# A change to a kernel

A Trainium2 kernel in raw Bass. Each change is traced through the code before it is run; then its result is given, and at the end why.

## The inputs

From the reference program:

~~~python
D_MODEL = 1024
BATCH = 1
SEQ = 512
DEPTH = 2
N_MIXERS = 2
N_GLA_LAYERS = (DEPTH + 1) // 2
N_SWA_LAYERS = DEPTH // 2
GLA_HEADS = 4
GLA_DK = D_MODEL // 2
GLA_DV = D_MODEL
GLA_HK = GLA_DK // GLA_HEADS
GLA_HV = GLA_DV // GLA_HEADS
GLA_GATE_RANK = 16
GLA_GATE_NORMALIZER = 16.0
GLA_CHUNK = 64
GLA_IN = 2 * GLA_DK + 2 * GLA_DV + GLA_GATE_RANK
SWA_HEAD_DIM = 64
SWA_Q_HEADS = D_MODEL // SWA_HEAD_DIM
SWA_GROUP = 8
SWA_KV_HEADS = SWA_Q_HEADS // SWA_GROUP
SWA_WINDOW = 128
SWA_BLOCK = SWA_WINDOW
SWA_IN = (SWA_Q_HEADS + 2 * SWA_KV_HEADS) * SWA_HEAD_DIM
D_FF = 4 * D_MODEL
NORM_EPS = 1e-6
POOL_WINDOWS = (2, 4, 8, 16)
POOL_GROUP = D_MODEL // 8
POOL_WIDTH = POOL_GROUP * len(POOL_WINDOWS)
SSM_D_INNER = D_MODEL
SSM_HEAD_DIM = 64
SSM_HEADS = SSM_D_INNER // SSM_HEAD_DIM
SSM_GROUPS = 2
SSM_STATE = 128
SSM_CONV = 4
SSM_CHUNK = 128
SSM_CONV_DIM = SSM_D_INNER + 2 * SSM_GROUPS * SSM_STATE
EVEN_IN = POOL_WIDTH + SSM_D_INNER + SSM_CONV_DIM + SSM_HEADS
def setup_inputs(seed=0):
    out = dict(first_inputs(seed))
    for name, value in second_inputs(seed + 1).items():
        if name != "x":
            out[name + "_2"] = value
    return out
def setup_inputs(seed=0):
    import zlib
    import numpy as np
    out = dict(_drawn_inputs(seed))
    spreads = {}
    factors = {'gla_b_gate_up': 8.0,
     'swa_sinks': 7.274,
     'pool_scale_2': 3.714,
     'conv_b_2': 8.0,
     'd_skip_2': 8.0,
     'ssm_norm_w_2': 4.522,
     'q_norm_w_2': 8.0,
     'kv_norm_w_2': 5.023,
     'fgate_b_2': 29.944}
    for name, (base, spread) in spreads.items():
        noise = np.random.default_rng([zlib.crc32(name.encode()), seed]).standard_normal(out[name].shape)
        drawn = base * np.exp(spread * noise) if base else spread * noise
        out[name] = __import__('jax').numpy.asarray(drawn.astype(out[name].dtype))
    for name, factor in factors.items():
        out[name] = (out[name] * factor).astype(out[name].dtype)
    return out
~~~

## The kernel

This version passes the check below. Parts that the changes do not touch are left out, as marked.

~~~python
import itertools
from contextlib import ExitStack
from dataclasses import dataclass
import numpy as np
import concourse.bass as bass
from concourse import mybir
F32 = mybir.dt.float32
F32R = mybir.dt.float32r
U32 = mybir.dt.uint32
BF16 = mybir.dt.bfloat16
ALU = mybir.AluOpType
ACT = mybir.ActivationFunctionType
AX = mybir.AxisListType.X
P = 128
T = 512
NT = 4
# ... lines 17 to 26 left out
V_MIXPRE, V_MLPPRE, V_BQ, V_BK, V_PSC, V_CW, V_CB, V_SN, V_QN, V_KN = 0, 16, 32, 40, 42, 46, 94, 106, 114, 118
NV = 120
R_BG, R_GN, R_BV, R_SINK, R_DTB, R_ALOG, R_DSK, R_FB = 0, 512, 768, 896, 912, 928, 944, 960
NR_ = 968
def shape_constants():
# ... lines 32 to 51 left out
    rope = np.zeros((P, 2 * T + P), np.float32)
# ... lines 53 to 59 left out
class Sig:
    def __init__(self, sem):
        self.sem, self.n, self.at = sem, 0, {}
    def tick(self, *key, by=1):
        self.n += by
        if key:
            self.at[key] = self.n
        return by
    def name(self, *key):
        self.at[key] = self.n
class Waits:
    def __init__(self, e, counted):
        self.e, self.counted, self.passed = e, counted, {}
    def wait_ge(self, sig, *key):
        value = sig.n if not key else sig.at[key] if self.counted else sig.at.get(key, 0)
        if self.passed.get(sig, 0) < value:
            self.passed[sig] = value
            self.e.wait_ge(sig.sem, value)
# ... lines 78 to 83 left out
def program(nc, d, out):
    with ExitStack() as ctx:
        base = [(nc.sbuf_base + 31) // 32 * 32]
        end = nc.sbuf_top
        def at(name, off, shape, dt=F32):
            return nc.alloc_sbuf_tensor_at(name, shape, dt, offset=off)
        def sb(name, shape, dt=F32):
# ... lines 91 to 97 left out
        ah_off = base[0]
        AH = sb("AH", [P, 8, T], F32R)
        al_off = base[0]
        AL = sb("AL", [P, 8, T], F32R)
# ... lines 102 to 105 left out
        VC = sb("VC", [P, NV])
        ROWS = sb("ROWS", [P, NR_])
        ST = sb("ST", [P, 256])
        JUNK = sb("JUNK", [P, D])
        SM = sb("SM", [P, 3, 4, 8])
# ... lines 111 to 122 left out
        PS = [ctx.enter_context(nc.psum_tensor(f"PS{i}", [P, 512], F32)) for i in range(8)]
# ... lines 124 to 155 left out
        sQ = take("Q", [P, 16, T], F32R)
        sKH = take("KH", [P, 2, T], F32R)
        sKL = take("KL", [P, 2, T], F32R)
        sV = take("V", [P, NT, P])
        sS = take("S", [P, 6, 512])
        sPT = take("PT", [P, 4, 512])
# ... lines 162 to 187 left out
        oMQ = take("MQ", [96, 8, T])
# ... lines 189 to 195 stand in the diff
        take = region("og_", gb_off, gb_end)
        oS = take("S", [P, 4, 512])
        oPT = take("PT", [P, 2, 512])
        mm = Sig(ctx.enter_context(nc.semaphore("matmul_done")))
        sc = Sig(ctx.enter_context(nc.semaphore("scalar_done")))
        ve = Sig(ctx.enter_context(nc.semaphore("vector_done")))
        po = Sig(ctx.enter_context(nc.semaphore("pool_done")))
# ... lines 203 to 210 left out
        BA, BB = [0, 1, 2, 3], [4, 5, 6, 7]
        AHL = [(AH[:, k, :], AL[:, k, :]) for k in range(8)]
        stream = []
        first = {}
        def cols(w, c0, n):
            return lambda kc: [(0, n, w[kc * P:(kc + 1) * P, c0:c0 + n])]
        def row(ap, n):
            return ap.rearrange("(o n) -> o n", o=1).broadcast_to((P, n))
        def vcol(c):
            return VC[:, c:c + 1]
# ... lines 221 to 244 left out
        def weight_hi(e, w, i):
# ... lines 246 to 252 left out
        def weight_lo(e, w, i):
# ... lines 254 to 259 left out
        def weight_steps(put, e, w, name, nk, k0=0):
            for kc in range(k0, nk):
                put(e, w, first[name] + kc + NS)
                yield kc
        def gemm(e, w, name, kind, src, nk, xs, banks, ready, held, mw=P, head=None, tail=0):
# ... lines 265 to 268 left out
            def three(kc, m, cs=slice(0, T)):
                s, n, (xh, xl), b = (i0 + kc) % NS, width(i0 + kc), xs[kc], banks[m]
                last, start = kc == nk - 1, kc == 0 and cs.start == 0
                free = head is not None
# ... lines 273 to 280 left out
                ts = slice(m * P, (m + 1) * P)
# ... lines 282 to 318 left out
                        q.then_inc(mm.sem, mm.tick("done", name, m))
# ... lines 320 to 334 left out
                        q.then_inc(mm.sem, mm.tick("done", name, m))
# ... lines 336 to 339 left out
        def run(steps):
            for _ in steps:
                pass
# ... lines 343 to 353 left out
        def act_feat(e, w, name, half, banks, gain, free, js=range(4)):
# ... lines 355 to 368 left out
        def dve_feat(e, w, name, half, banks, gain, free, js=range(4)):
# ... lines 370 to 386 left out
        def feats(name):
            return lambda kc, half: [(ve, "feat", name, half, kc)]
# ... lines 389 to 402 left out
        def pe_rms_close(e, w, name, wsrc, nk, xs, ready, held, evict="sum", head=None):
# ... lines 404 to 421 left out
        def dve_put(e, w, name, t, cg, b, other, w_row, wtok):
# ... lines 423 to 429 left out
            ap, at = other(t, cg)
# ... lines 431 to 456 left out
        def act_rms_close(e, w, name, nk, other, gain, normed, free, head=None):
# ... lines 458 to 477 left out
        def dve_rms_close(e, w, name, other, w_row, wtok, gain, normed, free, head=None):
# ... lines 479 to 528 left out
        def pe_ln_close(e, w, name, wsrc, nk, xs, ready, held, b0, b1):
            steps = gemm(e, w, name + ".0", "T", wsrc(0), nk, xs, b0, ready, held)
# ... lines 531 to 546 left out
            e.bn_stats(bn(t, cg), o).then_inc(ve.sem, ve.tick("stats", name, t, cg))
# ... lines 548 to 562 left out
        def dve_ln_close(e, w, name, b0, b1, scale, g, b_, gtok, free, last=False):
# ... lines 564 to 576 left out
        def act_ln_close(e, w, name, nk, b1, free, last=False):
# ... lines 578 to 645 left out
                            sc.sem, sc.tick("part", name, t, cg))
# ... lines 647 to 757 left out
                            ve.sem, ve.tick("part", name, t, cg))
# ... lines 759 to 786 left out
        def pe_gla(e, w, held):
# ... lines 788 to 845 left out
            def scores(t):
                ts, b = slice(t * P, (t + 1) * P), gB[0]
                w.wait_ge(*held[b])
                w.wait_ge(po, "qdec", 3)
                w.wait_ge(ve, "kinv", 3)
                for h in range(4):
                    q = e.matmul(PS[b][:, h * P:(h + 1) * P], gKI[:, h, ts], gQ[:, h, ts], start=True, stop=True)
                q.then_inc(mm.sem, mm.tick("att", t))
                held[b] = (ve, "att", t)
# ... lines 855 to 945 left out
                        e.activation(gKI[:, t, :], gKI[:, t, :], ACT.Exp, scale=-1.0).then_inc(sc.sem, sc.tick("exp", t))
# ... lines 947 to 1000 left out
        def dve_gla(e, w):
# ... lines 1002 to 1049 left out
            def scores(t):
                w.wait_ge(mm, "att", t)
                w.wait_ge(po, "zero")
                if t > 1:
                    w.wait_ge(mm, "gout", t - 2)
                e.copy_predicated(gAT[:, t % 2, :, :], trib_u, PS[gB[0]][:, :].rearrange("p (h c) -> p h c", h=4)).then_inc(
                    ve.sem, ve.tick("att", t))
# ... lines 1057 to 1133 left out
        class Group:
# ... lines 1135 to 1141 left out
            scale: float = 1.0
            sink: object = None
# ... lines 1144 to 1151 stand in the diff
                    for c in range(0, 4, H):
                        self.pairs.append((G, c, H))
                    self.last.append(len(self.pairs) - 1)
                self.n = len(self.pairs)
            def ends(self, u):
                return self.groups[self.last.index(u)] if u in self.last else None
            def scores(self, u, par):
                G, c, H = self.pairs[u]
                return self.S[2 * (u % 3) + par][:, 0:H * G.W]
# ... lines 1161 to 1166 stand in the diff
            def stat(self, u, k, par):
                G, c, H = self.pairs[u]
# ... lines 1169 to 1180 stand in the diff
                    w.wait_ge(sc, "masks")
                    for i in range(H):
                        for par in range(2):
                            G.score(e, w, PS[b + par][:, i * W:(i + 1) * W], 2 * (c + i) + par, i == 0)
# ... lines 1185 to 1189 left out
                    for par in range(2):
                        for i in range(H):
                            q = e.matmul(PS[b + par][:, i * W + m0:(i + 1) * W], MB[:, 2 * P:3 * P],
                                         MB[:, 2 * P - W + m0:2 * P], start=False, stop=True, skip_group_check=True)
                        q.then_inc(mm.sem, mm.tick("score", name, u, par))
                        held[b + par] = (sc, "exp", name, u, par)
                v = u - 2
# ... lines 1197 to 1219 stand in the diff
                        for kb in range(nk):
                            for par in range(2):
                                o = PS[b][64 * par:64 * par + 64, (c + i) * P:(c + i + per) * P]
                                q = e.matmul(o.rearrange("p (h n) -> p h n", h=per), G.v(2 * (c + i) + par, kb),
                                             p4[par][:, i:i + per, kb, :], start=kb == 0, stop=kb == nk - 1,
                                             skip_group_check=True)
# ... lines 1226 to 1254 stand in the diff
                        if u >= 3:
                            w.wait_ge(mm, "turned", name, u - 3, par)
                        for i in range(H):
                            h = 2 * (c + i) + par
                            e.activation(S[:, i * W:(i + 1) * W], PS[b + par][:, i * W:(i + 1) * W], ACT.Exp,
                                         bias=SM[:, gs, 1, h:h + 1], scale=G.scale,
                                         accum_out=SM[:, gs, 2, h:h + 1]).then_inc(sc.sem, sc.tick("exp", name, u, par))
# ... lines 1262 to 1283 stand in the diff
                        if G.sink is not None:
                            e.tensor_reduce(A.stat(u, 0, par), src, AX, ALU.max).then_inc(ve.sem, ve.tick("max", name, u))
                        else:
                            e.tensor_reduce(A.stat(u, 1, par), src, AX, ALU.max, negate=True).then_inc(
                                ve.sem, ve.tick("negmax", name, u, par))
                    if G.sink is not None:
                        hl = slice(G.sink + 2 * c, G.sink + 2 * c + 2 * H)
                        w.wait_ge(ve, "max", name, u)
                        w.wait_ge(ve, "nsink")
# ... lines 1293 to 1327 stand in the diff
            k0 = max(0, t - 1)
            def score(e, w, o, h, first):
                w.wait_ge(ve, "swa.k", 1)
                q, ks = sQ[:, 8 * kv + h, t * P:(t + 1) * P], slice(k0 * P, k0 * P + W)
# ... lines 1332 to 1339 stand in the diff
            run(gemm(e, w, "swa.q0", "F", cols(sw, 0, 512), 8, AHL, BB, feats("mlp0"), held,
# ... lines 1341 to 1360 stand in the diff
            return GB[:, 2, cg * 512:(cg + 1) * 512], (ld["gains1"], 0)
# ... lines 1362 to 1369 stand in the diff
                    for z in range(2):
# ... lines 1371 to 1411 stand in the diff
            e.activation(t1, z, ACT.Abs).then_inc(sc.sem, sc.tick(name, "abs"))
            w.wait_ge(sc, name, "abs")
            e.activation(t1, t1, ACT.Exp, scale=-1.0).then_inc(sc.sem, sc.tick(name, "exp"))
            w.wait_ge(ve, name, "rest")
            e.activation(ln, u, ACT.Ln).then_inc(sc.sem, sc.tick(name, "ln"))
        def dve_log1p(e, w, name, t1, u, dd, ln):
            w.wait_ge(sc, name, "exp")
            e.tensor_scalar(u, t1, 1.0, None, ALU.add).then_inc(ve.sem, ve.tick())
            w.wait_ge(ve)
            e.tensor_scalar(dd, u, -1.0, None, ALU.add).then_inc(ve.sem, ve.tick())
            w.wait_ge(ve)
            e.tensor_tensor(dd, t1, dd, ALU.subtract).then_inc(ve.sem, ve.tick(name, "rest"))
            w.wait_ge(sc, name, "ln")
            e.reciprocal(u, u).then_inc(ve.sem, ve.tick())
# ... lines 1426 to 1434 left out
        DT = [a.rearrange("p (t e) -> p t e", t=NT) for a in DTF]
# ... lines 1436 to 1451 left out
        def pe_even(e, w, held):
# ... lines 1453 to 1456 left out
            def pool_mean(g):
                b, gs = eA[g], slice(g * P, (g + 1) * P)
# ... lines 1459 to 1555 left out
            def products(g):
# ... lines 1557 to 1559 left out
                for t in range(NT):
                    ts = slice(t * P, (t + 1) * P)
# ... lines 1562 to 1629 left out
        def act_even(e, w):
# ... lines 1631 to 1711 left out
            for u in range(18):
                if u < 16:
# ... lines 1714 to 1718 left out
                    for t in range(NT):
                        e.activation(eL[:, u % 3, t, :], PS[eA[2 + u % 2]][:, t * P:(t + 1) * P], ACT.Exp,
                                     bias=DT[6][:, t, u:u + 1]).then_inc(sc.sem, sc.tick("l", u))
# ... lines 1722 to 1729 left out
        def dve_even(e, w):
# ... lines 1731 to 1823 left out
            def add(g, t):
# ... lines 1825 to 1870 left out
        def pool_even(e, w):
# ... lines 1872 to 1888 left out
            def gate(g, t):
                w.wait_ge(ve, "y", g, t)
                w.wait_ge(sc, "z", t, g)
                gs = slice(g * T, (g + 1) * T)
                e.tensor_tensor(Y[:, t, gs], Y[:, t, gs], ACC[g][:, t, :], ALU.mult).then_inc(po.sem, po.tick("yz", g, t))
# ... lines 1894 to 1903 left out
                e.tensor_tensor(stc(4, t), stc(3, t), CK[:, C_PW:C_PW + 1], ALU.pow).then_inc(po.sem, po.tick("yrstd", t))
            pool_ln_close(e, w, "ev.out", 12)
# ... lines 1906 to 1912 stand in the diff
        COS, SIN, PERM = oROPE[:, 0:T], oROPE[:, T:2 * T], oROPE[:, 2 * T:2 * T + P]
        S5 = [ST[:, 160 + 32 * j:192 + 32 * j] for j in range(3)]
        def causal_group(fox, t):
            W, vv, c = (t + 1) * P, oV if fox else oMV, 0 if fox else 512
# ... lines 1917 to 1923 left out
            def mla_score(e, w, o, h, first):
                w.wait_ge(ve, "mk", 3)
                w.wait_ge(ld["key_rope"], 0)
                w.wait_ge(po, "rope", 1)
                w.wait_ge(sc, "nope", 2)
                w.wait_ge(ve, "nope", 3)
                e.matmul(o, oMQ[:, h, t * P:W], oMK[:, h, 0:W], start=first, stop=False, skip_group_check=True)
            return Group(t, c // P, W, P, fox_score if fox else mla_score, lambda h, kb: vv[:, kb, h * 64:h * 64 + 64],
                         gate=gate if fox else None)
# ... lines 1933 to 1939 stand in the diff
                return [(0, 288, ow[r, 2056:2344]), (288, 8, ow[r, 1536:1544])]
            run(gemm(e, w, "odd.l", "T", lsrc, 8, AHL, oB1, feats("ffn0"), held,
                     head=lambda: pe_feat(e, w, "ffn0", x_tile, lambda t: (ve, "x", "ffn0", t), 1, BB, held)))
# ... lines 1943 to 1952 left out
            def rotate(x, n, b, *key):
                if held.get(b):
                    w.wait_ge(*held[b])
                w.wait_ge(ld["rope"], 0)
                e.matmul(PS[b][0:n, :], PERM[0:n, 0:n], x, start=True, stop=True).then_inc(mm.sem, mm.tick(*key))
                held[b] = (ve, *key)
# ... lines 1959 to 1994 left out
            for kc in gemm(e, w, "odd.v", "T", cols(ow, 1024, 512), 8, AHL, oB1, feats("ffn0"), held):
                if kc in LAT:
# ... lines 1997 to 2001 left out
                    q.then_inc(mm.sem, mm.tick("lat", c))
                    held[b] = (ve, "latf", c)
            for t in range(NT):
                held[oB1[t]] = (sc, "ov", t)
            def lat(c0):
# ... lines 2007 to 2035 stand in the diff
        def act_odd(e, w):
            w.wait_ge(mm, "done", "ffn0.1", 3)
            load(e, "rope", (oROPE[:, :], d["k_rope"]))
# ... lines 2039 to 2041 left out
            for kc in weight_steps(weight_hi, e, w, "odd.c", 8):
                if kc == 5:
                    w.wait_ge(mm, "f")
                    e.activation(oFR[:, :], CK[0:96, 0:T], ACT.Copy, scale=0.0).then_inc(sc.sem, sc.tick("frow0"))
# ... lines 2046 to 2061 left out
            for m in range(4):
                w.wait_ge(mm, "done", "odd.k", m)
                e.activation(oK[:, m, :], PS[oB2[m]][:, :], ACT.Copy).then_inc(sc.sem, sc.tick("ok", m))
            for kc in weight_steps(weight_hi, e, w, "odd.v", 8):
                if kc in LAT:
                    c, b = LAT[kc]
                    w.wait_ge(mm, "lat", c)
                    e.activation(AH[:, c, :], PS[b][:, :], ACT.Copy, scale=vcol(V_QN + c if c < 4 else V_KN + c - 4)).then_inc(
                        sc.sem, sc.tick("latf", c))
            for t in range(NT):
                w.wait_ge(mm, "done", "odd.v", t)
                e.activation(oV[:, t, :], PS[oB1[t]][:, :], ACT.Copy).then_inc(sc.sem, sc.tick("ov", t))
# ... lines 2074 to 2096 stand in the diff
        def dve_odd(e, w):
            dve_feat(e, w, "ffn0", 1, BB, None, [])
            for t in range(NT):
                w.wait_ge(mm, "done", "odd.l", t)
                e.tensor_copy(Y[:, t, 512:808], PS[oB1[t]][:, 0:296]).then_inc(ve.sem, ve.tick("lat", t))
            w.wait_ge(ve, "lat", 3)
            e.tensor_tensor(F[0], Y[:, :, 800:808],
                            ROWS[:, R_FB:R_FB + 8].rearrange("p (o e) -> p o e", o=1).broadcast_to((P, NT, 8)),
                            ALU.add).then_inc(ve.sem, ve.tick("softminus", "z"))
            dve_log1p(e, w, "softminus", S5[0], S5[1], S5[2], oF[:, 1, :])
            e.scalar_tensor_tensor(oF[:, 0, :], oF[:, 0, :], 0.0, oF[:, 1, :], ALU.min, ALU.subtract).then_inc(
# ... lines 2108 to 2124 left out
            e.tensor_scalar(ST[:, 8:12], ST[:, 8:12], 1.0 / 512, 1e-6, ALU.mult, ALU.add).then_inc(
# ... lines 2126 to 2133 left out
            for m in range(4):
                w.wait_ge(mm, "done", "odd.q", m)
                e.tensor_scalar(oQ[:, m, :], PS[oB1[m]][:, :], 0.125, None, ALU.mult).then_inc(ve.sem, ve.tick("oq", m))
            for c, b in LAT.values():
# ... lines 2138 to 2157 stand in the diff
            run(weight_steps(weight_lo, e, w, "odd.l", 8))
            e.memset(TB[:, 0, 0:384], 0.0).then_inc(po.sem, po.tick("kr0"))
            w.wait_ge(po, "kr0")
            w.wait_ge(ve, "lat", 3)
            e.tensor_copy(TB[:, 0, 0:384].rearrange("p (t n) -> p t n", t=NT)[:, :, 64:96], Y[:, :, 768:800]).then_inc(
                po.sem, po.tick("kr"))
            for kc in weight_steps(weight_lo, e, w, "odd.c", 8):
                if kc == 4:
                    w.wait_ge(mm, "krot")
                    e.tensor_tensor(KR, KR, COS[0:96, :], ALU.mult).then_inc(po.sem, po.tick("kcos"))
                    w.wait_ge(po, "kcos")
                    w.wait_ge(ve, "krot")
                    e.tensor_tensor(KR, KR, KT, ALU.add).then_inc(po.sem, po.tick("krope"))
            w.wait_ge(ve, "latms")
# ... lines 2172 to 2190 stand in the diff
            pe_gla(e, w, held)
            pe_mlp(e, w, "mlp0", 0, feats("gla.out"), held,
                   lambda: pe_feat(e, w, "gla.out", y_tile, hn("gla.out"), 1, BA, held))
            pe_feat(e, w, "mlp0", y_tile, hn("mlp0"), 0, BA, held)
# ... lines 2195 to 2306 left out
~~~

## The check

Each version is built for the chip and then run in the instruction-level simulator with its race detector on. The run must end, and the outputs must be finite and agree with the reference within bounds. A version can fail by a data race, a semaphore race, a deadlock, NaN or inf, wrong values, a read of memory that it has not written, or a refusal by the build. The simulator fills memory that was never written with NaN and refuses most reads of bytes that still belong to an earlier tile.

## Change 1, to the kernel above

~~~diff
--- before.py
+++ after.py
@@ -189,7 +189,7 @@
         oMV = take("MV", [P, NT, T])
         oROPE = take("ROPE", [P, 2 * T + P])
         oF = take("F", [P, 4, 32])
-        oQT = at("o_QT", al_off + 4 * T * 4, [P, 2, T])
+        oQT = at("o_QT", ah_off + 6 * T * 4, [P, 2, T])
         oQR = at("o_QR", al_off + 6 * T * 4, [P, 2, T])
         oMK = at("o_MK", y_off, [96, 8, T])
         oFR = at("o_FR", tb_off + (D + T) * 4, [96, T], F32R)
@@ -1144,8 +1144,9 @@
             shared: bool = False
             i: int = 0
         class Attention:
-            def __init__(self, name, groups, S, PT, free, spread):
+            def __init__(self, name, groups, S, PT, free, spread, sb, tb, ob):
                 self.name, self.groups, self.S, self.PT, self.free, self.spread = name, groups, S, PT, free, spread
+                self.sb, self.tb, self.ob = sb, tb, ob
                 self.pairs, self.last = [], []
                 for i, G in enumerate(groups):
                     G.i, H = i, 512 // G.W
@@ -1161,6 +1162,10 @@
             def turned(self, u, par):
                 G, c, H = self.pairs[u]
                 return self.PT[2 * (u % 2) + par][:, 0:H * G.W]
+            def copier(self, u, par):
+                return ve if self.spread and par and u % 2 else sc
+            def divider(self, par):
+                return po if self.spread and par else ve
             def stats(self, u, k):
                 G, c, H = self.pairs[u]
                 return SM[:, G.i % 3, k, 2 * c:2 * c + 2 * H]
@@ -1169,12 +1174,12 @@
                 return SM[:, G.i % 3, k, 2 * c + par:2 * c + 2 * H:2]
             def features(self):
                 return lambda kc, half: [(ve, "put", self.name, G.i) for G in self.groups if G.c <= kc < G.c + 4]
-        def pe_attention(e, w, A, held):
+        def pe_attention(e, w, A, held, steps):
             n, name = A.n, A.name
-            for u in range(n + 3):
+            for u in steps:
                 if u < n:
                     G, c, H = A.pairs[u]
-                    W, b = G.W, 2 * (u % 2)
+                    W, b = G.W, A.sb + 2 * (u % 2)
                     for par in range(2):
                         if held.get(b + par):
                             w.wait_ge(*held[b + par])
@@ -1197,23 +1202,23 @@
                 if 0 <= v < n:
                     G, c, H = A.pairs[v]
                     for par in range(2):
-                        b, S = 4 + par, A.scores(v, par)
+                        b, S = A.tb + par, A.scores(v, par)
                         if held.get(b):
                             w.wait_ge(*held[b])
-                        w.wait_ge(po if A.spread else ve, "prob", name, v, par)
+                        w.wait_ge(A.divider(par), "prob", name, v, par)
                         for j in range(H * G.W // P):
                             q = e.transpose(PS[b][:, j * P:(j + 1) * P], S[:, j * P:(j + 1) * P], IDENT)
                         q.then_inc(mm.sem, mm.tick("turned", name, v, par))
-                        held[b] = (ve if A.spread and par else sc, "turned", name, v, par)
+                        held[b] = (A.copier(v, par), "turned", name, v, par)
                 v = u - 3
                 if 0 <= v < n:
                     G, c, H = A.pairs[v]
-                    b, nk = 6 + G.i % 2, G.W // P
+                    b, nk = A.ob + G.i % 2, G.W // P
                     if v == 0 or A.last[G.i - 1] == v - 1:
                         if held.get(b):
                             w.wait_ge(*held[b])
-                    w.wait_ge(sc, "turned", name, v, 0)
-                    w.wait_ge(ve if A.spread else sc, "turned", name, v, 1)
+                    for par in range(2):
+                        w.wait_ge(A.copier(v, par), "turned", name, v, par)
                     p4 = [A.turned(v, par).rearrange("p (h k n) -> p h k n", h=H, k=nk) for par in range(2)]
                     per = H if G.shared else 1
                     for i in range(0, H, per):
@@ -1226,29 +1231,31 @@
                     q.then_inc(mm.sem, mm.tick("pv", name, v))
                     if A.last[G.i] == v:
                         held[b] = (ve, "put", name, G.i)
-        def act_attention(e, w, A):
+        def act_attention(e, w, A, steps):
             n, name = A.n, A.name
-            for u in range(n + 4):
+            for u in steps:
                 G = A.ends(u - 4)
                 if G is not None:
                     w.wait_ge(mm, "pv", name, u - 4)
                     for at in A.free:
                         w.wait_ge(*at)
                     e.activation(AH[:, G.c:G.c + 4, G.t * P:(G.t + 1) * P],
-                                 PS[6 + G.i % 2][:, :].rearrange("p (c n) -> p c n", c=4), ACT.Copy).then_inc(
+                                 PS[A.ob + G.i % 2][:, :].rearrange("p (c n) -> p c n", c=4), ACT.Copy).then_inc(
                                      sc.sem, sc.tick("put", name, G.i))
                 v = u - 2
                 if 0 <= v < n:
-                    for par in range(1 if A.spread else 2):
+                    for par in range(2):
+                        if A.copier(v, par) is not sc:
+                            continue
                         o = A.turned(v, par)
                         w.wait_ge(mm, "turned", name, v, par)
                         if v >= 2:
                             w.wait_ge(mm, "pv", name, v - 2)
-                        e.activation(o, PS[4 + par][:, 0:o.shape[1]], ACT.Copy).then_inc(
+                        e.activation(o, PS[A.tb + par][:, 0:o.shape[1]], ACT.Copy).then_inc(
                             sc.sem, sc.tick("turned", name, v, par))
                 if u < n:
                     G, c, H = A.pairs[u]
-                    W, gs, b = G.W, G.i % 3, 2 * (u % 2)
+                    W, gs, b = G.W, G.i % 3, A.sb + 2 * (u % 2)
                     for par in range(2):
                         S = A.scores(u, par)
                         w.wait_ge(ve, "negmax", name, u, par)
@@ -1262,22 +1269,12 @@
                     if G.sink is not None:
                         w.wait_ge(ve, "sink", name, u)
                         e.activation(A.stats(u, 3), A.stats(u, 3), ACT.Exp).then_inc(sc.sem, sc.tick("sink", name, u))
-        def dve_attention(e, w, A):
+        def dve_attention(e, w, A, steps):
             n, name = A.n, A.name
-            for u in range(n + 5):
-                x = u - 1
-                if 0 <= x < n:
-                    sums = A.stats(x, 2)
-                    if A.pairs[x][0].sink is not None:
-                        w.wait_ge(sc, "sink", name, x)
-                        e.tensor_tensor(sums, sums, A.stats(x, 3), ALU.add).then_inc(ve.sem, ve.tick("sums", name, x))
-                        w.wait_ge(ve, "sums", name, x)
-                    else:
-                        w.wait_ge(sc, "exp", name, x, 1)
-                    e.reciprocal(sums, sums).then_inc(ve.sem, ve.tick("recip", name, x))
+            for u in steps:
                 if u < n:
                     G, c, H = A.pairs[u]
-                    b = 2 * (u % 2)
+                    b = A.sb + 2 * (u % 2)
                     for par in range(2):
                         src = PS[b + par][:, 0:H * G.W].rearrange("p (h w) -> p h w", h=H)
                         w.wait_ge(mm, "score", name, u, par)
@@ -1293,35 +1290,45 @@
                         e.scalar_tensor_tensor(A.stats(u, 1), A.stats(u, 0), -G.scale, NSINK[:, hl], ALU.mult,
                                                ALU.min).then_inc(ve.sem, ve.tick("negmax", name, u, 0))
                         ve.name("negmax", name, u, 1)
-                if A.spread and 0 <= u - 2 < n:
-                    o = A.turned(u - 2, 1)
-                    w.wait_ge(mm, "turned", name, u - 2, 1)
-                    if u >= 4:
-                        w.wait_ge(mm, "pv", name, u - 4)
-                    e.tensor_copy(o, PS[5][:, 0:o.shape[1]]).then_inc(ve.sem, ve.tick("turned", name, u - 2, 1))
-                if u < n and G.sink is not None:
-                    w.wait_ge(ve, "negmax", name, u, 1)
-                    e.tensor_tensor(A.stats(u, 3), ROWS[:, R_SINK + hl.start:R_SINK + hl.stop], A.stats(u, 1),
-                                    ALU.add).then_inc(ve.sem, ve.tick("sink", name, u))
-                if not A.spread and 0 <= x < n:
+                        w.wait_ge(ve, "negmax", name, u, 1)
+                        e.tensor_tensor(A.stats(u, 3), ROWS[:, R_SINK + hl.start:R_SINK + hl.stop], A.stats(u, 1),
+                                        ALU.add).then_inc(ve.sem, ve.tick("sink", name, u))
+                v = u - 2
+                if 0 <= v < n and A.copier(v, 1) is ve:
+                    o = A.turned(v, 1)
+                    w.wait_ge(mm, "turned", name, v, 1)
+                    if v >= 2:
+                        w.wait_ge(mm, "pv", name, v - 2)
+                    e.tensor_copy(o, PS[A.tb + 1][:, 0:o.shape[1]]).then_inc(ve.sem, ve.tick("turned", name, v, 1))
+                x = u - 1
+                if 0 <= x < n:
+                    sums = A.stats(x, 2)
+                    if A.pairs[x][0].sink is not None:
+                        w.wait_ge(sc, "sink", name, x)
+                        e.tensor_tensor(sums, sums, A.stats(x, 3), ALU.add).then_inc(ve.sem, ve.tick("sums", name, x))
+                        w.wait_ge(ve, "sums", name, x)
+                    else:
+                        w.wait_ge(sc, "exp", name, x, 1)
+                    e.reciprocal(sums, sums).then_inc(ve.sem, ve.tick("recip", name, x))
                     w.wait_ge(ve, "recip", name, x)
-                    normalise(e, A, x, ve)
+                    for par in range(2):
+                        if A.divider(par) is ve:
+                            divide(e, A, x, par, ve)
                 G = A.ends(u - 4)
                 if G is not None:
                     c, ts = slice(G.c, G.c + 4), slice(G.t * P, (G.t + 1) * P)
                     w.wait_ge(sc, "put", name, G.i)
-                    e.tensor_tensor(AL[:, c, ts], PS[6 + G.i % 2][:, :].rearrange("p (c n) -> p c n", c=4),
+                    e.tensor_tensor(AL[:, c, ts], PS[A.ob + G.i % 2][:, :].rearrange("p (c n) -> p c n", c=4),
                                     AH[:, c, ts].bitcast(F32), ALU.subtract).then_inc(ve.sem, ve.tick("put", name, G.i))
-        def normalise(e, A, x, done):
+        def divide(e, A, x, par, done):
             G, c, H = A.pairs[x]
-            for par in range(2):
-                p3 = A.scores(x, par).rearrange("p (h w) -> p h w", h=H)
-                r = A.stat(x, 2, par).rearrange("p (h o) -> p h o", o=1).broadcast_to((P, H, G.W))
-                e.tensor_tensor(p3, p3, r, ALU.mult).then_inc(done.sem, done.tick("prob", A.name, x, par))
-        def pool_attention(e, w, A):
-            for x in range(A.n):
-                w.wait_ge(ve, "recip", A.name, x)
-                normalise(e, A, x, po)
+            p3 = A.scores(x, par).rearrange("p (h w) -> p h w", h=H)
+            r = A.stat(x, 2, par).rearrange("p (h o) -> p h o", o=1).broadcast_to((P, H, G.W))
+            e.tensor_tensor(p3, p3, r, ALU.mult).then_inc(done.sem, done.tick("prob", A.name, x, par))
+        def pool_attention(e, w, A, pairs):
+            for x in pairs:
+                w.wait_ge(ve, "prob", A.name, x, 0)
+                divide(e, A, x, 1, po)
         sw = d["swa_w_in"][0]
         def swa_group(t, kv):
             W = P if t == 0 else 2 * P
@@ -1332,8 +1339,8 @@
                 e.matmul(o, q, sKH[:, kv, ks], start=first, stop=False, skip_group_check=True)
                 e.matmul(o, q, sKL[:, kv, ks], start=False, stop=False, skip_group_check=True)
             return Group(t, 4 * kv, W, W, score, lambda h, kb: sV[:, k0 + kb, kv * 64:kv * 64 + 64], scale=0.125, sink=8 * kv, shared=True)
-        SWA = Attention("swa", [swa_group(t, kv) for t in range(NT) for kv in range(2)], [sS[:, j, :] for j in range(6)],
-                        [sPT[:, j, :] for j in range(4)], [(mm, "done", "swa.v", 3)], True)
+        SWA = Attention("swa", [swa_group(t, kv) for kv in range(2) for t in range(NT)], [sS[:, j, :] for j in range(6)],
+                        [sPT[:, j, :] for j in range(4)], [(mm, "done", "swa.q1", 3)], True, 4, 0, 2)
         def hn(name):
             return lambda t: (ve, "hn", name, t)
         def pe_swa(e, w, held):
@@ -1341,20 +1348,22 @@
                      head=lambda: pe_feat(e, w, "mlp0", y_tile, hn("mlp0"), 1, BA, held)))
             for m in range(4):
                 held[BB[m]] = (ve, "swa.q", m)
+            def ksrc(kc):
+                r = slice(kc * P, (kc + 1) * P)
+                return [(64 * j, 64, sw[r, 1024 + 64 * (j // 2):1088 + 64 * (j // 2)]) for j in range(4)]
+            run(gemm(e, w, "swa.k", "F", ksrc, 8, AHL, BA, feats("mlp0"), held))
+            for m in range(2):
+                held[BA[m]] = (ve, "swa.k", m)
+            run(gemm(e, w, "swa.v", "T", cols(sw, 1152, 128), 8, AHL, BB, feats("mlp0"), held))
+            for t in range(NT):
+                held[BB[t]] = (ve, "swa.v", t)
+            w.wait_ge(ve, "swa.q", 3)
+            pe_attention(e, w, SWA, held, range(2))
             run(gemm(e, w, "swa.q1", "F", cols(sw, 512, 512), 8, AHL, BA, feats("mlp0"), held))
             for m in range(4):
                 held[BA[m]] = (ve, "swa.q", 4 + m)
-            def ksrc(kc):
-                r = slice(kc * P, (kc + 1) * P)
-                return [(64 * j, 64, sw[r, 1024 + 64 * (j // 2):1088 + 64 * (j // 2)]) for j in range(4)]
-            run(gemm(e, w, "swa.k", "F", ksrc, 8, AHL, BB, feats("mlp0"), held))
-            for m in range(2):
-                held[BB[m]] = (ve, "swa.k", m)
-            run(gemm(e, w, "swa.v", "T", cols(sw, 1152, 128), 8, AHL, BA, feats("mlp0"), held))
-            for t in range(NT):
-                held[BA[t]] = (ve, "swa.v", t)
             w.wait_ge(ve, "swa.v", 3)
-            pe_attention(e, w, SWA, held)
+            pe_attention(e, w, SWA, held, range(2, SWA.n + 3))
             pe_rms_close(e, w, "swa.out", lambda cg: cols(d["swa_w_out"][0], cg * 512, 512), 8, AHL, SWA.features(), held)
             pe_feat(e, w, "swa.out", y_tile, hn("swa.out"), 0, BA, held)
         def swa_bias(t, cg):
@@ -1362,8 +1371,7 @@
         def act_swa(e, w):
             act_feat(e, w, "mlp0", 1, BA, V_MIXPRE + 8, [])
             w.wait_ge(ve, "vecs")
-            for g in range(2):
-                run(weight_steps(weight_hi, e, w, f"swa.q{g}", 8))
+            def q_out(g):
                 for m in range(4):
                     c = 4 * g + m
                     w.wait_ge(mm, "done", f"swa.q{g}", m)
@@ -1371,41 +1379,54 @@
                         r = slice(64 * z, 64 * z + 64)
                         e.activation(sQ[r, 2 * c + z, :], PS[(BB, BA)[g][m]][r, :], ACT.Identity,
                                      bias=VC[r, V_BQ + c:V_BQ + c + 1]).then_inc(sc.sem, sc.tick("swa.q", c))
+            run(weight_steps(weight_hi, e, w, "swa.q0", 8))
+            q_out(0)
             run(weight_steps(weight_hi, e, w, "swa.k", 8))
             for m in range(2):
                 w.wait_ge(mm, "done", "swa.k", m)
-                e.activation(sKH[:, m, :], PS[BB[m]][:, :], ACT.Identity, bias=vcol(V_BK + m)).then_inc(
+                e.activation(sKH[:, m, :], PS[BA[m]][:, :], ACT.Identity, bias=vcol(V_BK + m)).then_inc(
                     sc.sem, sc.tick("swa.k", m))
             run(weight_steps(weight_hi, e, w, "swa.v", 8))
-            act_attention(e, w, SWA)
+            for kc in weight_steps(weight_hi, e, w, "swa.q1", 8):
+                if kc in (1, 3):
+                    act_attention(e, w, SWA, [kc // 2])
+            q_out(1)
+            act_attention(e, w, SWA, range(2, SWA.n + 4))
             w.wait_ge(ve, "x", "mlp0", 3)
             load(e, "gains1", (GB[:, 0, :], row(d["ln_mix_post"][1], D)), (GB[:, 1, :], row(d["ln_mlp_post"][1], D)),
                  (GB[:, 2, :], row(d["swa_b_out"][0], D)))
             act_rms_close(e, w, "swa.out", 8, swa_bias, V_MLPPRE + 8, True, [(mm, "done", "swa.out.1", 3)])
         def dve_swa(e, w):
             dve_feat(e, w, "mlp0", 1, BA, V_MIXPRE + 8, [])
-            for c in range(8):
-                w.wait_ge(sc, "swa.q", c)
-                for z in range(2):
-                    r, o = slice(64 * z, 64 * z + 64), slice(64 - 64 * z, 128 - 64 * z)
-                    e.scalar_tensor_tensor(sQ[o, 2 * c + z, :], PS[(BB, BA)[c // 4][c % 4]][r, :],
-                                           VC[r, V_BQ + c:V_BQ + c + 1], sQ[r, 2 * c + z, :].bitcast(F32), ALU.add,
-                                           ALU.subtract).then_inc(ve.sem, ve.tick("swa.q", c))
+            def q_rest(g):
+                for c in range(4 * g, 4 * g + 4):
+                    w.wait_ge(sc, "swa.q", c)
+                    for z in range(2):
+                        r, o = slice(64 * z, 64 * z + 64), slice(64 - 64 * z, 128 - 64 * z)
+                        e.scalar_tensor_tensor(sQ[o, 2 * c + z, :], PS[(BB, BA)[g][c % 4]][r, :],
+                                               VC[r, V_BQ + c:V_BQ + c + 1], sQ[r, 2 * c + z, :].bitcast(F32), ALU.add,
+                                               ALU.subtract).then_inc(ve.sem, ve.tick("swa.q", c))
+            q_rest(0)
             for m in range(2):
                 w.wait_ge(sc, "swa.k", m)
-                e.scalar_tensor_tensor(sKL[:, m, :], PS[BB[m]][:, :], vcol(V_BK + m), sKH[:, m, :].bitcast(F32), ALU.add,
+                e.scalar_tensor_tensor(sKL[:, m, :], PS[BA[m]][:, :], vcol(V_BK + m), sKH[:, m, :].bitcast(F32), ALU.add,
                                        ALU.subtract).then_inc(ve.sem, ve.tick("swa.k", m))
             for t in range(NT):
                 w.wait_ge(mm, "done", "swa.v", t)
-                e.tensor_tensor(sV[:, t, :], PS[BA[t]][:, 0:P], ROWS[:, R_BV:R_BV + P], ALU.add).then_inc(
+                e.tensor_tensor(sV[:, t, :], PS[BB[t]][:, 0:P], ROWS[:, R_BV:R_BV + P], ALU.add).then_inc(
                     ve.sem, ve.tick("swa.v", t))
-            dve_attention(e, w, SWA)
+            dve_attention(e, w, SWA, range(2))
+            q_rest(1)
+            dve_attention(e, w, SWA, range(2, SWA.n + 4))
             dve_rms_close(e, w, "swa.out", swa_bias, GB[:, 0, :], (ld["gains1"], 0), V_MLPPRE + 8, True,
                           [(mm, "done", "swa.out.1", 3)])
         def pool_swa(e, w):
-            for part in ("swa.q0", "swa.q1", "swa.k", "swa.v"):
+            for part in ("swa.q0", "swa.k", "swa.v"):
                 run(weight_steps(weight_lo, e, w, part, 8))
-            pool_attention(e, w, SWA)
+            for kc in weight_steps(weight_lo, e, w, "swa.q1", 8):
+                if kc == 4:
+                    pool_attention(e, w, SWA, [0])
+            pool_attention(e, w, SWA, range(1, SWA.n))
             pool_rms_close(e, w, "swa.out", 8, True)
         def act_log1p(e, w, name, z, t1, u, ln):
             w.wait_ge(ve, name, "z")
@@ -1906,7 +1927,7 @@
         ow, wuq, wukv = d["odd_w_in_2"][0], d["w_uq_2"][0], d["w_ukv_2"][0]
         oB1, oB2 = BA, BB
         oBK = [oB2[2], oB2[3], oB2[0], oB2[1]]
-        LAT = {2: (0, oB2[0]), 3: (1, oB2[1]), 4: (4, oB2[2]), 5: (5, oB2[3]), 6: (2, oB2[0]), 7: (3, oB2[1])}
+        LAT = {2: (0, oB2[0]), 3: (1, oB2[1]), 4: (2, oB2[2]), 5: (3, oB2[3]), 6: (4, oB2[0]), 7: (5, oB2[1])}
         F = [oF[:, j, :].rearrange("p (t e) -> p t e", t=NT) for j in range(4)]
         KR = TB[0:96, 1, 0:512]
         KT = TB[0:96, 0, 512:1024]
@@ -1933,7 +1954,7 @@
         ODD = Attention("odd", [causal_group(f, t) for f in (True, False) for t in range(NT)],
                         [oS[:, j, :] for j in range(4)] + [JUNK[:, 0:512], JUNK[:, 512:1024]],
                         [oPT[:, 0, :], oPT[:, 1, :], TB[:, 0, 0:512], TB[:, 0, 512:1024]],
-                        [(mm, "done", "odd.nope", 3), (po, "rope", 1), (sc, "nope", 2), (ve, "nope", 3)], False)
+                        [(mm, "done", "odd.nope", 3), (po, "rope", 1), (sc, "nope", 2), (ve, "nope", 3)], False, 0, 4, 6)
         def pe_odd(e, w, held):
             def lsrc(kc):
                 r = slice(kc * P, (kc + 1) * P)
@@ -2007,29 +2028,29 @@
                 return lambda kc, half: [(ve, "latf", c0 + kc)]
             def kv(z):
                 return lambda kc: [(0, 512, wukv[kc * P:(kc + 1) * P, :].rearrange("p (h z n) -> p h z n", h=8, z=2)[:, :, z, :])]
-            run(gemm(e, w, "odd.mk", "F", kv(0), 2, AHL[4:6], oBK, lat(4), held))
-            for m in range(4):
-                held[oBK[m]] = (ve, "mk", m)
-            run(gemm(e, w, "odd.mv", "T", kv(1), 2, AHL[4:6], oB1, lat(4), held))
-            for t in range(NT):
-                held[oB1[t]] = (sc, "mv", t)
             def uq(c0, c1):
                 return lambda kc: [(0, 8 * (c1 - c0),
                                     wuq[kc * P:(kc + 1) * P, :].rearrange("p (h n) -> p h n", h=8)[:, :, c0:c1])]
             run(gemm(e, w, "odd.rope", "F", uq(64, 96), 4, AHL[0:4], oB2[2:4], lat(0), held))
             for m in range(2):
                 held[oB2[2 + m]] = (sc, "qr", m)
-            for kc in gemm(e, w, "odd.nope", "F", uq(0, 64), 4, AHL[0:4], oB1, lat(0), held):
-                if kc < 2:
-                    w.wait_ge(sc, "qr", kc)
-                    rotate(oQR[:, kc, :], P, oB2[kc], "qrot", kc)
+            for kc in gemm(e, w, "odd.mk", "F", kv(0), 2, AHL[4:6], oB1, lat(4), held):
+                w.wait_ge(sc, "qr", kc)
+                rotate(oQR[:, kc, :], P, oB2[kc], "qrot", kc)
             for m in range(4):
-                held[oB1[m]] = (ve if m % 2 else sc, "nope", m)
+                held[oB1[m]] = (ve, "mk", m)
+            run(gemm(e, w, "odd.mv", "T", kv(1), 2, AHL[4:6], oBK, lat(4), held))
+            for t in range(NT):
+                held[oBK[t]] = (sc, "mv", t)
             w.wait_ge(ve, "pair")
             w.wait_ge(ve, "oq", 3)
             w.wait_ge(sc, "ok", 3)
+            pe_attention(e, w, ODD, held, range(2))
+            run(gemm(e, w, "odd.nope", "F", uq(0, 64), 4, AHL[0:4], oBK, lat(0), held))
+            for m in range(4):
+                held[oBK[m]] = (ve if m % 2 else sc, "nope", m)
             w.wait_ge(sc, "mv", 3)
-            pe_attention(e, w, ODD, held)
+            pe_attention(e, w, ODD, held, range(2, ODD.n + 3))
             run(pe_ln_close(e, w, "odd.out", lambda cg: cols(d["odd_w_out_2"][0], cg * 512, 512), 8, AHL, ODD.features(),
                             held, BA, BB))
             pe_feat(e, w, "odd.out", x_tile, lambda t: (ve, "x", "odd.out", t), 0, BB, held)
@@ -2074,23 +2095,25 @@
             w.wait_ge(po, "krope")
             load(e, "key_rope", (oMK[64:96, :, :], TB[64:96, 1, 0:512].rearrange("p (o n) -> p o n", o=1)
                                  .broadcast_to((32, 8, 512))))
-            run(weight_steps(weight_hi, e, w, "odd.mk", 2))
-            run(weight_steps(weight_hi, e, w, "odd.mv", 2))
-            for t in range(NT):
-                w.wait_ge(mm, "done", "odd.mv", t)
-                e.activation(oMV[:, t, :], PS[oB1[t]][:, :], ACT.Copy).then_inc(sc.sem, sc.tick("mv", t))
             run(weight_steps(weight_hi, e, w, "odd.rope", 4))
             for m in range(2):
                 w.wait_ge(mm, "done", "odd.rope", m)
                 e.activation(oQR[:, m, :], PS[oB2[2 + m]][:, :], ACT.Copy, scale=96.0 ** -0.5).then_inc(
                     sc.sem, sc.tick("qr", m))
-            run(weight_steps(weight_hi, e, w, "odd.nope", 4))
+            run(weight_steps(weight_hi, e, w, "odd.mk", 2))
+            run(weight_steps(weight_hi, e, w, "odd.mv", 2))
+            for t in range(NT):
+                w.wait_ge(mm, "done", "odd.mv", t)
+                e.activation(oMV[:, t, :], PS[oBK[t]][:, :], ACT.Copy).then_inc(sc.sem, sc.tick("mv", t))
+            for kc in weight_steps(weight_hi, e, w, "odd.nope", 4):
+                if kc < 2:
+                    act_attention(e, w, ODD, [kc])
             for m in (0, 2):
                 w.wait_ge(mm, "done", "odd.nope", m)
                 for z in range(2):
-                    e.activation(oMQ[0:64, 2 * m + z, :], PS[oB1[m]][64 * z:64 * z + 64, :], ACT.Copy,
+                    e.activation(oMQ[0:64, 2 * m + z, :], PS[oBK[m]][64 * z:64 * z + 64, :], ACT.Copy,
                                  scale=96.0 ** -0.5).then_inc(sc.sem, sc.tick("nope", m))
-            act_attention(e, w, ODD)
+            act_attention(e, w, ODD, range(2, ODD.n + 4))
             for kc in act_ln_close(e, w, "odd.out", 8, BB, [(mm, "done", "odd.out.1", 3)]):
                 if kc == 2:
                     load(e, "ln_mix1", (GB[:, 0, :], row(d["ln_mix_g_2"][1], D)), (GB[:, 1, :], row(d["ln_mix_b_2"][1], D)))
@@ -2138,20 +2161,21 @@
                 w.wait_ge(sc, "latf", c)
                 e.scalar_tensor_tensor(AL[:, c, :], PS[b][:, :], vcol(V_QN + c if c < 4 else V_KN + c - 4),
                                        AH[:, c, :].bitcast(F32), ALU.mult, ALU.subtract).then_inc(ve.sem, ve.tick("latf", c))
+            for m in range(2):
+                w.wait_ge(mm, "qrot", m)
+                e.tensor_tensor(oQT[:, m, :], PS[oB2[m]][:, :], SIN, ALU.mult).then_inc(ve.sem, ve.tick("qrot", m))
             for m in range(4):
                 w.wait_ge(mm, "done", "odd.mk", m)
                 for z in range(2):
-                    e.tensor_copy(oMK[0:64, 2 * m + z, :], PS[oBK[m]][64 * z:64 * z + 64, :]).then_inc(
+                    e.tensor_copy(oMK[0:64, 2 * m + z, :], PS[oB1[m]][64 * z:64 * z + 64, :]).then_inc(
                         ve.sem, ve.tick("mk", m))
-            for m in range(2):
-                w.wait_ge(mm, "qrot", m)
-                e.tensor_tensor(oQT[:, m, :], PS[oB2[m]][:, :], SIN, ALU.mult).then_inc(ve.sem, ve.tick("qrot", m))
+            dve_attention(e, w, ODD, range(2))
             for m in (1, 3):
                 w.wait_ge(mm, "done", "odd.nope", m)
                 for z in range(2):
-                    e.tensor_scalar(oMQ[0:64, 2 * m + z, :], PS[oB1[m]][64 * z:64 * z + 64, :], 96.0 ** -0.5, None,
+                    e.tensor_scalar(oMQ[0:64, 2 * m + z, :], PS[oBK[m]][64 * z:64 * z + 64, :], 96.0 ** -0.5, None,
                                     ALU.mult).then_inc(ve.sem, ve.tick("nope", m))
-            dve_attention(e, w, ODD)
+            dve_attention(e, w, ODD, range(2, ODD.n + 4))
             dve_ln_close(e, w, "odd.out", BA, BB, ALPHA, GB[:, 0, :], GB[:, 1, :], (ld["ln_mix1"], 0),
                          [(mm, "done", "odd.out.1", 3)])
         def pool_odd(e, w):
@@ -2172,19 +2196,20 @@
             e.tensor_tensor(ST[:, 20:24], ST[:, 16:20], CK[:, C_PW:C_PW + 4], ALU.pow).then_inc(po.sem, po.tick("latrstd"))
             w.wait_ge(ve, "cqms")
             e.tensor_tensor(ST[:, 12:16], ST[:, 8:12], CK[:, C_PW:C_PW + 4], ALU.pow).then_inc(po.sem, po.tick("cqrstd"))
-            for part, nk in (("odd.q", 8), ("odd.k", 8), ("odd.v", 8), ("odd.mk", 2), ("odd.mv", 2), ("odd.rope", 4)):
+            for part, nk in (("odd.q", 8), ("odd.k", 8), ("odd.v", 8), ("odd.rope", 4)):
                 run(weight_steps(weight_lo, e, w, part, nk))
-            for kc in weight_steps(weight_lo, e, w, "odd.nope", 4):
-                if kc < 2:
-                    w.wait_ge(mm, "qrot", kc)
-                    e.tensor_tensor(oQR[:, kc, :], oQR[:, kc, :], COS, ALU.mult).then_inc(po.sem, po.tick("qcos", kc))
-                    w.wait_ge(po, "qcos", kc)
-                    w.wait_ge(ve, "qrot", kc)
-                    for j in range(4):
-                        js = slice(32 * j, 32 * j + 32)
-                        e.tensor_tensor(oMQ[64:96, 4 * kc + j, :], oQR[js, kc, :], oQT[js, kc, :], ALU.add).then_inc(
-                            po.sem, po.tick("rope", kc))
-                        w.wait_ge(po, "rope", kc)
+            for kc in weight_steps(weight_lo, e, w, "odd.mk", 2):
+                w.wait_ge(mm, "qrot", kc)
+                e.tensor_tensor(oQR[:, kc, :], oQR[:, kc, :], COS, ALU.mult).then_inc(po.sem, po.tick("qcos", kc))
+                w.wait_ge(po, "qcos", kc)
+                w.wait_ge(ve, "qrot", kc)
+                for j in range(4):
+                    js = slice(32 * j, 32 * j + 32)
+                    e.tensor_tensor(oMQ[64:96, 4 * kc + j, :], oQR[js, kc, :], oQT[js, kc, :], ALU.add).then_inc(
+                        po.sem, po.tick("rope", kc))
+                    w.wait_ge(po, "rope", kc)
+            for part, nk in (("odd.mv", 2), ("odd.nope", 4)):
+                run(weight_steps(weight_lo, e, w, part, nk))
             pool_ln_close(e, w, "odd.out", 8)
         def tensor(e, w):
             held = {}
~~~

### Trace

1. Hunks in order.
- `oQT` moves from `al_off + 4*T*4` (AL chunks 4-5) to `ah_off + 6*T*4` (AH chunks 6-7).
- `Attention` gains `sb, tb, ob` (score, transpose and output bank bases), `copier` and `divider`.
- The `pe/act/dve_attention` loops take `steps`, and `pool_attention` takes `pairs`. DVE order within a step changes, and `normalise` becomes `divide` per parity.
- SWA: groups run kv-major, banks are 4/0/2, free is `swa.q1`. Gemm order is q0, k, v, two score steps, q1, rest.
- LAT: c order becomes 0,1,2,3,4,5.
- ODD: banks 0/4/6. Gemm order is rope, mk (with rotates), mv, two score steps, nope, rest. ACT, DVE and Pool are reordered to match.

2. `oQT` bytes. [P,2,T] F32 is 4096 bytes at offset 12288 of AH's 16384, so it ends exactly at AH's end. The old place would now clash, since `odd.mv` reads `AHL[4:6]` after the rotates. Who else holds AH 6-7? `odd.v` reads all eight chunks, but DVE writes `oQT` only after `w.wait_ge(mm, "qrot", m)`, which PE issues two gemms later; matmuls complete in program order (the Trainium skill, TensorE page). The `latf` writes stop at c=5. The MLA puts write AH 4-7 on ACT after `(po, "rope", 1)`, the last Pool read of `oQT`. DVE's AL puts follow `(sc, "put", ...)`, so `oQR` in AL 6-7 is covered too.

3. LAT. At kc the chunk c is 0..5 for kc 2..7, so c < kc always; the old table had c = kc at 4 and 5. Overwriting AH[c] under `odd.v` is therefore less tight than before. Banks: kc 2-5 use 4,5,6,7 and kc 6,7 use 4,5 again. `held[b] = (ve, "latf", c)` guards reuse, and DVE walks `LAT.values()` in the same order. The PE lines that form each latent are left out (1997-2001); the first use of every bank is unchanged.

4. SWA pair list. t=0 has W=128, H=4, one pair; t=1..3 have W=256, H=2, two pairs. That is 7 per kv, n=14, groups of 1,2,2,2,1,2,2,2. kv=0 covers u=0..6 and reads sQ 0..7, which come from q0; kv=1 starts at u=7.

5. Early score inputs. PE passes `w.wait_ge(ve, "swa.q", 3)`, and `score` waits `(ve, "swa.k", 1)`; DVE's k ticks follow `(sc, "swa.k", m)`, so both halves of K and Q exist. Scores u=0 use banks 4,5 and u=1 banks 6,7, held by `(ve, "swa.v", t)`. Steps 0 and 1 have v<0, so only scores are issued.

6. Is sQ 8..15 ready at u=7? `w.wait_ge(ve, "swa.v", 3)` no longer implies it, because v now precedes `q_rest(1)`. The other route: at u=2 transposes take banks 0,1 held by `(ve, "swa.q", 4)` and 5; at u=3 PV of group 0 takes bank 2, held by 6; at u=4 v=1 opens group 1 in bank 3, held by `(ve, "swa.q", 7)`. PE passes that three steps before u=7, so the read is ordered.

7. Interleave with q1. PE issues scores 0,1, then q1.
- ACT: at kc=1 `[kc // 2]` is step 0, at kc=3 step 1, then `q_out(1)`.
- DVE: negmax 0, negmax 1, then x=0, which waits `(sc, "sink", "swa", 0)` from ACT's kc=1; then `q_rest(1)`.
- Pool: at kc=4 waits `(ve, "prob", "swa", 0, 0)`.

Could PE starve for weights? `put` for a chunk precedes the yield and prepares `NS` ahead; ACT blocks at kc=1 only on negmax 0, which needs score 0, issued before q1. Pool at kc=4 needs DVE's u=1 and ACT's kc=1, neither of which needs later q1 chunks. No cycle. PE, ACT and Pool all use the order q0, k, v, q1.

8. Middle step, u=5.
- PE: score 5 in banks 6,7 waits exp 3. Transposes v=3 wait prob 3: DVE par 0, Pool par 1, both from DVE step 4. PV v=2 waits both copiers of 2; `copier(2,1)` is `sc`.
- ACT: copies v=3 par 0 only, after `(mm, "pv", 1)` from PE step 4, then exp 5 after `(mm, "turned", 2, par)`.
- DVE: negmax 5 and sink 5; copy v=3 par 1, since 3 is odd; then x=4 waits ACT's sink 4.

Each wait points to an earlier or same-step item already issued. PT slot 1 always belongs to ACT and slot 3 to DVE, with writers gated by `pv` of v-2.

9. Ends of the loops. PE goes to u=16 (v=13). ACT and DVE go to u=17, where `ends(13)` is the last put. DVE dropped n+5 to n+4, but its last x is 13 at u=14 and its last put is at u=17: nothing is lost. Negative `ends` arguments are not in `last`, giving None.

10. SM reuse. Slots are `G.i % 3`. The last pair of group i-3 is at most u-4 (two middle groups hold at least three pairs, in ODD's 1,2,4,4 as well). ACT's exp at u waits `turned u-3`, which needed Pool's prob u-3, so Pool's read of k=2 is over. In-place recip and the divides are separated by `w.wait_ge(ve, "recip", ...)`; Pool enters after `(ve, "prob", x, 0)`, later than recip. `hl` is now used only inside the sink branch that defines it.

11. AH and AL puts in SWA wait `(mm, "done", "swa.q1", 3)`, now the last gemm reading AHL. DVE puts follow ACT's. Bank reads of one output by ACT then DVE are serial through `(sc, "put", ...)`, as the Trainium skill's PSUM collision rule needs. Score reads are serial through `negmax`.

12. ODD through the rotates. Rope uses banks 6,7 (held latf 2,3), waiting latf 0..3. mk uses banks 0-3 (held ov); its two yields match two rotates, which wait `(sc, "qr", kc)` and use banks 4,5 held by latf 4,5. ACT's qr needs only rope done. DVE does qrot 0,1 and then mk. Pool in mk step kc waits mm qrot, then multiplies `oQR` after PE read it, then waits ve qrot. The weight order rope, mk, mv, nope agrees on all engines.

13. ODD rest. mv uses `oBK` = 6,7,4,5, held by qr 0,1 and qrot 0,1; ACT reads `PS[oBK[t]]`. Scores 0,1 use banks 0-3, held by mk. nope uses `oBK` held by mv; its consumers on ACT (0,2) and DVE (1,3) read `oBK[m]` too. Banks 4-7 then carry nope holds into transposes and outputs. DVE's `range(2)` waits exp 0 from ACT's nope kc=0, which needs score 0, negmax 0 and PE's use of nope chunk 0; PE's nope matmuls wait for no exp, so nope cannot stall on it. MLA scores keep explicit waits for mk, rope, nope and key_rope; free keeps nope, rope.

14. PV inputs and scratch. `(sc, "mv", 3)` precedes step 2, and the first two steps read no V. The TB slots for PT are written at v=1, step 3, past the rotations. With `spread` False, `divider` is ve and `copier` is sc, so ODD needs no Pool loop. All Pool operands are in SBUF.

15. Weighing. No fault was found. The riskiest new access is the kv=1 score read of sQ, closed by `held[BA[m]] = (ve, "swa.q", 4 + m)` on bank 3 at u=4; next is `oQT` in AH, closed by `(po, "rope", 1)` in free. Residual doubt lies in the left-out gemm and latent lines. The forecast is a pass.

Verdict before the run: it passes the check (chance of passing: 90 in 100).

### Result

The version passed the check. It also gave the right result on a Trainium2 chip.

## Why change 1 passed

A near version failed with a data race:

~~~text
RaceCondition: Single-core race (core 0)
WRITE(o_QT_110) without proper synchronization with prior op READ(AL_50) which is PE instruction #8773, but this WRITE is only synchronized with PE instructions through #8757.
Prior Instruction I-10118 :  PE Matmult out=[dt.float32@PS6_set:[[512, 128], [1, 512]]] in=[dt.float32r@WH_51_set+2048:[[3072, 128], [1, 512]], dt.float32r@AL_50_set+2048:[[4096, 128], [1, 128]]] start_tensor_calc=False stop_tensor_calc=False tile_size=(128, 128) tile_position=(0, 0) 
[cut]
~~~

From that version to this one:

~~~diff
--- before.py
+++ after.py
@@ -190,5 +190,5 @@
         oROPE = take("ROPE", [P, 2 * T + P])
         oF = take("F", [P, 4, 32])
-        oQT = at("o_QT", al_off + 4 * T * 4, [P, 2, T])
+        oQT = at("o_QT", ah_off + 6 * T * 4, [P, 2, T])
         oQR = at("o_QR", al_off + 6 * T * 4, [P, 2, T])
         oMK = at("o_MK", y_off, [96, 8, T])
~~~

The place most easily broken is DVE's `e.tensor_tensor(oQT[:, m, :], ...)`, which waits only `w.wait_ge(mm, "qrot", m)`. That covers matmuls up to the rotate.

In the passing kernel before the change, `odd.mk` and `odd.mv` were issued before the rotates, so the wait also covered their reads of `AHL[4:6]`. Now the rotates sit inside `odd.mk`, and `odd.mv` follows them.

The near version kept `oQT` at `al_off + 4 * T * 4`, which is AL chunks 4 and 5. Its message names a read at AL+2048: 2048 / 512 = chunk 4, output PS6 = `oBK[0]`, so the `odd.mv` read for t = 0. That read is PE #8773, while the write is synchronized only through #8757. The writer's line is cut; likely it is the m = 0 write, whose bytes are chunk 4.

Here `ah_off + 6 * T * 4` puts `oQT` in AH chunks 6 and 7. `odd.rope`, `odd.mk`, `odd.mv` and `odd.nope` read only chunks 0 to 5. `odd.v` reads 6 and 7 but precedes the rotates, and matmuls complete in program order (the Trainium skill, TensorE page). The later MLA puts wait `(po, "rope", 1)`.

The deciding rule, that a wait orders nothing issued after its increment, comes from the code and message.

The trace in hindsight. Step 2 decided it: it named the near version's clash ("`odd.mv` reads `AHL[4:6]` after the rotates") and closed the new place. Step 15 ranked it second.

False, both harmless:
- Step 7, "ACT blocks at kc=1 only on negmax 0": ACT also waits `w.wait_ge(ve, "sink", name, u)`, which DVE issues in the same step.
- Step 11, "now the last gemm reading AHL": `swa.out` reads AHL later; `swa.q1` is the last before the puts.

Steps 3, 7, 12 and 13 lean on left-out lines (the latent matmuls, `NS`, the gemm's yields); the simulator and chip runs settle those doubts for this version.

To carry over. When a change reorders matmul groups around a semaphore increment, recheck each scratch buffer aliased onto an operand: a write waiting on that increment is no longer ordered after reads now issued behind it.
